# A change to a kernel

A Trainium2 kernel in raw Bass. Each change is traced through the code before it is run; then its result is given, and at the end why.

## The inputs

From the reference program:

~~~python
D_MODEL = 1024
BATCH = 1
SEQ = 256
DEPTH = 2
N_BRANCH = 4
BRANCH_WIDTH = 256
Q_BLOCK = 128
EPS = 1e-6
NEG_BIG = -1e30
DSA_HEADS = 4
DSA_HEAD_DIM = 64
DSA_Q_LATENT = 128
DSA_KV_LATENT = 128
IDX_HEADS = 8
IDX_DIM = 32
TOPK_MAX = 256
RWKV_HEADS = 4
RWKV_HEAD_DIM = 64
RWKV_LORA_W = 64
RWKV_LORA_A = 64
RWKV_LORA_G = 128
RWKV_GN_EPS = 64e-5
MLSTM_HEADS = 4
MLSTM_QK_DIM = 32
MLSTM_V_DIM = 64
MLSTM_CHUNK = 64
CONV_WIDTH = 4
GATE_SOFTCAP = 15.0
FOX_HEADS = 4
FOX_HEAD_DIM = 64
D_FF_DENSE = 2816
N_EXPERTS = 8
TOP_K_EXPERTS = 2
D_FF_EXPERT = 3584
N_DENSE_LAYERS = (DEPTH + 1) // 2
N_MOE_LAYERS = DEPTH // 2
DSA_SPLITS = (DSA_Q_LATENT, DSA_KV_LATENT, IDX_DIM, IDX_HEADS)
RWKV_WIDTH = RWKV_HEADS * RWKV_HEAD_DIM
RWKV_SPLITS = (RWKV_WIDTH, RWKV_WIDTH, RWKV_WIDTH, RWKV_LORA_W, RWKV_LORA_A, RWKV_LORA_G)
FOX_SPLITS = (FOX_HEADS * FOX_HEAD_DIM,) * 3 + (FOX_HEADS,)
GATE_SPLITS = (D_MODEL,) * N_BRANCH
D_IN = sum(GROUP_SPLITS)
~~~

The reference program's inputs, by name, type and shape:

~~~text
x: float32 [1, 256, 1024]
norm_mix_g: float32 [2, 1024]
w_in: float32 [2, 1024, 6964]
dsa_g_cq: float32 [2, 128]
dsa_g_ckv: float32 [2, 128]
dsa_g_kidx: float32 [2, 32]
dsa_w_uq: float32 [2, 128, 4, 128]
dsa_w_qidx: float32 [2, 128, 8, 32]
dsa_w_uv: float32 [2, 4, 128, 64]
rwkv_mu: float32 [2, 1024]
rwkv_w0: float32 [2, 256]
rwkv_w_up: float32 [2, 64, 256]
rwkv_a0: float32 [2, 256]
rwkv_a_up: float32 [2, 64, 256]
rwkv_g_up: float32 [2, 128, 256]
rwkv_k_k: float32 [2, 256]
rwkv_k_a: float32 [2, 256]
rwkv_r_k: float32 [2, 4, 64]
rwkv_ln_g: float32 [2, 256]
rwkv_ln_b: float32 [2, 256]
mlstm_conv_w: float32 [2, 4, 256]
mlstm_conv_b: float32 [2, 256]
mlstm_b_i: float32 [2, 4]
mlstm_b_f: float32 [2, 4]
mlstm_norm_g: float32 [2, 256]
fox_b_f: float32 [2, 4]
w_branch: float32 [2, 4, 256, 1024]
w_out: float32 [2, 1024, 1024]
norm_ffn_g: float32 [2, 1024]
ffn_w1: float32 [1, 1024, 2816]
ffn_w3: float32 [1, 1024, 2816]
ffn_w2: float32 [1, 2816, 1024]
moe_router: float32 [1, 1024, 8]
moe_w1: float32 [1, 8, 1024, 3584]
moe_w3: float32 [1, 8, 1024, 3584]
moe_w2: float32 [1, 8, 3584, 1024]
final_norm_g: float32 [1024]
~~~

## The kernel

This version passes the check below. Parts that the changes do not touch are left out, as marked.

~~~python
import numpy as np
import concourse.bass as bass
import concourse.mybir as mybir
F32 = mybir.dt.float32
F32R = mybir.dt.float32r
ALU = mybir.AluOpType
ACT = mybir.ActivationFunctionType
AX = mybir.AxisListType
P = 128
D = 1024
T = 256
TT = T // P
KC = D // P
LAYERS = 2
FF_DENSE = 2816
FF_EXPERT = 3584
EXPERTS = 8
# ... lines 18 to 34 left out
for _b, _n in enumerate(BRANCH_ORDER):
# ... lines 36 to 92 left out
EP_IN_BANK = [[n for n, b in EPISODES if b == k] for k in range(8)]
EP_NO = {n: EP_IN_BANK[b].index(n) for n, b in EPISODES}
# ... lines 95 to 99 left out
EXP_GROUPS = FF_EXPERT // 512
EXP_BLOCKS = FF_EXPERT // P
EXP_PIECES = 4 * EXP_GROUPS + EXP_BLOCKS // 2
# ... lines 103 to 109 stand in the diff
PLACE_RANK = [0, 4, 1, 5, 2, 6, 3, 7]
WIDE = [True, False, True, False, True, False, True, False]
HOLD = 96
THIRDS = HOLD // 32
PLACE_HOLDS = [HOLD if wide else P // 2 for wide in WIDE]
PLACE_MOST = [min(T, 2 * T // max(r, 1)) for r in PLACE_RANK]
OVER_PLACE = list(range(EXPERTS)) + [p for p in range(EXPERTS) if PLACE_MOST[p] > PLACE_HOLDS[p] + HOLD]
# ... lines 117 to 122 stand in the diff
    if n < PIECES:
        return EXPERT_SLOTS[(n - FIRST_EXPERT) % RING_EXPERT]
    return EXPERT_SLOTS[(n - PIECES) % RING_OVER]
RING_USES = []
for _n in range(PIECES + EXP_PIECES):
    RING_USES.append(1 + sum(ring_slot(_m) == ring_slot(_n) for _m in range(_n)))
SPLIT_GROUPS = [s for s in SCHEDULE if s in GROUPS or s.startswith("out")]
FIRST_OF = {}
# ... lines 131 to 150 left out
    at, out = 0, {}
# ... lines 152 to 158 left out
SMALL, N_SMALL = _columns([("w_uq", 512), ("w_qidx", 256), ("w_uv", 256), ("wa_up", 256), ("g_up", 256), ("router", 64),
# ... lines 160 to 166 left out
        at, n = CONST[name]
# ... lines 168 to 193 left out
def build(nc, x_in, stream, small_in, row_in, const_in, final_in, out):
    sems = {}
    def sem(name):
        if name not in sems:
            sems[name] = nc.alloc_semaphore(name)
        return sems[name]
    def sb(name, shape):
        return nc.alloc_sbuf_tensor(name, shape, F32)
    x = sb("resid", [P, TT, D])
    xn = sb("xn", [P, TT, D])
    small = sb("smalls", [P, N_SMALL])
# ... lines 205 to 207 left out
    place_i = nc.alloc_sbuf_tensor("place_i", [P, EXPERTS + OVERS], mybir.dt.int32)
    slab_at = -(-nc.sbuf_base // 32) * 32
    SLAB = (nc.sbuf_top - slab_at) // 32 * 8
    nc.alloc_sbuf_tensor("slab", [P, SLAB], F32)
    placed = [0]
    def place(name, shape, dtype):
        n = int(np.prod(shape[1:]))
        t = nc.alloc_sbuf_tensor_at(name, shape, dtype, offset=slab_at + 4 * placed[0])
        placed[0] += -(-n // 8) * 8
        assert placed[0] <= SLAB, (name, placed[0], SLAB)
        return t
    def both(name, shape):
        at = placed[0]
        plain = place(name, shape, F32)
        placed[0] = at
# ... lines 223 to 231 left out
    ARENA = SLAB - arena_at
    arena, arena_r = both("arena", [P, ARENA])
    placed[0] = placed_hT
    hT = place("hT", [P, KC, T], F32)
    placed[0] = arena_at
    high_dense = place("high_dense", [P, HIGH_DENSE - HIGH_MIX, PIECE], F32R)
    denseT_h = place("denseT_h", [P, DENSE_BLOCKS, T], F32R)
    denseT_l = place("denseT_l", [P, DENSE_BLOCKS, T], F32R)
    dsil = place("dsil", [P, 4, T], F32)
# ... lines 241 to 248 stand in the diff
    experts_at = placed[0] - arena_at
    def raw(n):
        i = ring_slot(n)
        if i < RING:
            return ring_a[:, i, :]
        return ring_b[:, i - RING, :] if i < RING + HIGH_MIX else ring_c[:, i - RING - HIGH_MIX, :]
# ... lines 255 to 259 left out
    def piece_in(n):
        return sem(f"piece{ring_slot(n)}_in")
    pb = [nc.alloc_psum_tensor(f"bank{i}", [P, 512], F32) for i in range(8)]
    ROUNDED = ("negtri", "pick", "ident")
    def c_(name):
        at, n = CONST[name]
        return const_r[:, at:at + n].bitcast(F32) if name in ROUNDED else const[:, at:at + n]
    def exact(name):
        at, n = CONST[name]
        return const_r[:, at:at + n]
    def s_(l, name):
        at, n = SMALL[name]
        return small[:, at:at + n]
    def r_(l, name):
        at, n = ROW[name]
        return row[:, at:at + n]
    top = [0]
    def area(*shape):
        n = int(np.prod(shape))
        a = arena[:, top[0]:top[0] + n]
        top[0] += n
        assert top[0] <= ARENA, top[0]
        if len(shape) == 2:
            a = a.rearrange("p (a b) -> p a b", a=shape[0])
        if len(shape) == 3:
            a = a.rearrange("p (a b c) -> p a b c", a=shape[0], b=shape[1])
        if len(shape) == 4:
            a = a.rearrange("p (a b c d) -> p a b c d", a=shape[0], b=shape[1], c=shape[2])
        return a
# ... lines 289 to 321 left out
    top[0] = shared
# ... lines 323 to 343 left out
    Ys, Yc, Yq = Wf, t0, cml
    rwkv_top = top[0]
    top[0] = max(attn_top, rwkv_top)
# ... lines 347 to 355 stand in the diff
    rtmp = area(TT, 64)
    over = area(8)
    of_expert = area(8, EXPERTS)
    of_place = area(8, EXPERTS + OVERS + 1)
    sits = area(EXPERTS, EXPERTS)
# ... lines 361 to 368 stand in the diff
        return pb[EP_BANK[name]]
    def full(eng, l, name):
        b = EP_BANK[name]
        eng.wait_ge(sem(f"bank{b}_full"), l * len(EP_IN_BANK[b]) + EP_NO[name] + 1)
    def drained(eng, l, name):
        b = EP_BANK[name]
        eng.wait_ge(sem(f"bank{b}_free"), l * len(EP_IN_BANK[b]) + EP_NO[name] + 1)
    def freed(name):
        return sem(f"bank{EP_BANK[name]}_free")
    def begin(eng, l, name):
        b = EP_BANK[name]
        before = l * len(EP_IN_BANK[b]) + EP_NO[name]
        if before:
            eng.wait_ge(sem(f"bank{b}_free"), before)
# ... lines 383 to 386 left out
    def tsl(tt):
        return slice(tt * P, tt * P + P)
# ... lines 389 to 391 left out
    def _(sp):
        sp.dma_start(x[:, :, :], x_in.rearrange("b (t p) d -> p (b t) d", p=P)).then_inc(sem("x_in"), 16)
        sp.dma_start(const[:, :], const_in).then_inc(sem("const_in"), 16)
        def load(n, before, i=None, step=0):
            src = stream[n] if i is None else stream[bass.ds(i * step + n, 1)].rearrange("a p n -> (a p) n")
            if before is not None:
                sp.wait_ge(sem("piece_used"), before + 1 if i is None else i * step + (before + 1))
            sp.dma_start(raw(n), src).then_inc(piece_in(n), 16)
        load(0, None)
        sp.dma_start(small[:, :], small_in[0]).then_inc(sem("small0_in"), 16)
        load(1, None)
        sp.dma_start(row[:, :], row_in[0:1, :].broadcast_to([P, N_ROW])).then_inc(sem("row0_in"), 16)
# ... lines 404 to 406 left out
        with sp.Fori(0, rounds) as i:
            for s in range(RING):
                load(RING + s, s, i, RING)
        for n in range(RING * (rounds + 1), FIRST_EXPERT):
            load(n, n - RING)
# ... lines 412 to 434 stand in the diff
                for j in range(EXP_PIECES):
                    load_placed(expert, j, PIECES + j, PIECES + j - RING_OVER, e)
        for tt in range(TT):
            sp.wait_ge(sem("out_ready"), tt + 1)
            sp.dma_start(out.rearrange("b (t p) d -> p (b t) d", p=P)[:, tt, :], xn[:, tt, :]).then_inc(sem("out_stored"), 16)
        sp.wait_ge(sem("out_stored"), 16 * TT)
    @block.tensor
    def _(pe):
        mm = nc.tensor.matmul
        pend = [0]
        ident = c_("ident")
        def smm(o, lhsT, rhs, start, stop):
            ins = mm(o, lhsT, rhs, start=start, stop=stop)
            if pend[0]:
                ins.then_inc(sem("piece_used"), pend[0])
                pend[0] = 0
            return ins
        def arrived(n, e=None):
            uses = 16 * RING_USES[n]
            pe.wait_ge(piece_in(n), uses if e is None else e * (16 * EXP_PIECES // RING_OVER) + uses)
# ... lines 455 to 463 left out
        def hparts(k, cols=slice(0, T)):
            return hT_h[:, k, cols], hT_l[:, k, cols]
        def fm_part(o, n0, kk, at, width, first=True, last=True):
            is_split(n0 + kk)
            for k in range(4):
                _, ins = parts(o, wparts(n0 + kk, k, 512, slice(at, at + width)), hparts(4 * kk + k),
                               first and kk == 0 and k == 0, last and kk == 1 and k == 3)
            return ins
        def tm_part(o, n0, kk, tt, at=0, width=512, first=True, last=True):
            is_split(n0 + kk)
            for k in range(4):
                _, ins = parts(o, hparts(4 * kk + k, tsl(tt)), wparts(n0 + kk, k, 512, slice(at, at + width)),
# ... lines 476 to 478 left out
        def quarter(l, step):
            q = quarters.get((l, step), 0)
            quarters[l, step] = q + 1
            n0 = FIRST_OF[l, step]
# ... lines 483 to 500 left out
                ins.then_inc(sem("piece_used"), 1)
# ... lines 502 to 705 left out
            def turn(ep, src):
                begin(pe, l, ep)
                for tt in range(TT):
                    for blk in range(2):
                        ins = nc.tensor.transpose(bank(ep)[:, tt * 256 + blk * P:tt * 256 + blk * P + P], src(blk, tt), ident)
                ins.then_inc(filled(ep), 1)
# ... lines 712 to 914 left out
        def dense():
            drained(pe, 0, "norm_ffn1")
            for g in range(DENSE_GROUPS):
                base = 0 if g % 2 else 4
                blocks = range(4 * g, min(4 * g + 4, DENSE_BLOCKS))
                for w in range(2):
                    n0 = FIRST_DENSE + 4 * g + 2 * w
                    for b in blocks:
                        if w == 0 and b >= 8:
                            pe.wait_ge(sem("dense_mul"), b - 7)
                        for k in range(KC):
# ... lines 926 to 930 left out
                            first, last = parts(pb[base + b % 4][:, w * T:w * T + T], wparts(n0 + k // 4, k % 4, 512, slice(c, c + P)),
                                                (hT_h[:, k, :], hT_l[:, k, :]), k == 0, k == KC - 1)
                            if b == blocks[-1] and k == 4:
                                first.then_inc(sem("piece_used"), 1)
# ... lines 935 to 937 left out
            for c in range(DENSE_BLOCKS // 2):
# ... lines 939 to 943 left out
                for tt in range(TT):
                    for k in range(2):
                        b = 2 * c + k
                        for half in range(2):
                            _, last = parts(pb[4 + 2 * tt + half][:, :], (denseT_h[:, b, tsl(tt)], denseT_l[:, b, tsl(tt)]),
# ... lines 949 to 958 left out
        def route():
# ... lines 960 to 967 left out
            mm(pb[5][:, 0:E1], c_("before"), took[:, 0, :], start=True, stop=True)
            mm(pb[5][:, E1:2 * E1], c_("ones")[:, 0:P], took[:, 0, :], start=True, stop=False)
# ... lines 970 to 998 stand in the diff
                    for q in range(4):
                        ins = smm(pb[bank0 + r // 2][32 * q:32 * q + 32, 256 * (r % 2):256 * (r % 2) + 256],
# ... lines 1001 to 1094 stand in the diff
        done = [0]
        def link(ins):
            done[0] += 1
            ins.then_inc(sem("act_chain"), 1)
            act_e.wait_ge(sem("act_chain"), done[0])
        def split_hi(n, used=None):
            act_e.wait_ge(piece_in(n), 16 * RING_USES[n])
            if used is not None:
                act_e.wait_ge(sem("piece_used"), used + 1)
            a(high(n), raw(n), ACT.Copy).then_inc(sem("split_hi"), 1)
# ... lines 1105 to 1299 left out
        for l in range(LAYERS):
            for s in SCHEDULE:
                following = next_split(l, s) if s in SPLIT_GROUPS else None
# ... lines 1303 to 1311 left out
            if l == 0:
# ... lines 1313 to 1318 left out
                def dense_high(g):
                    for b in range(4 * g, min(4 * g + 4, DENSE_BLOCKS)):
                        act_e.wait_ge(sem("dense_mul"), b + 1)
                        a(denseT_h[:, b, :], dsil[:, b % 4, :], ACT.Copy).then_inc(sem("dense_high"), 1)
# ... lines 1323 to 1329 left out
                        dense_high(g - 1)
        act_e.wait_ge(sem("top2_gap"), 1)
        a(rtmp[:, :, 34:35], rtmp[:, :, 33:34], ACT.Exp).then_inc(sem("top2_exp"), 1)
# ... lines 1333 to 1352 stand in the diff
                for q in range(2, 4):
# ... lines 1354 to 1384 stand in the diff
            link(a(hT_flat[tt], x[:, tt, :], ACT.Square, accum_out=stat[:, tt:tt + 1]))
            a(stat[:, 2 + tt:3 + tt], stat[:, tt:tt + 1], ACT.Sqrt, bias=c_("eps"), scale=1.0 / D).then_inc(sem("norm_std"), 1)
    @block.vector
    def _(ve):
        v = nc.vector
        done = [0]
        def link(ins):
            done[0] += 1
            ins.then_inc(sem("vec_chain"), 1)
            ve.wait_ge(sem("vec_chain"), done[0])
        def tt_(o, i0, i1, op):
            return v.tensor_tensor(o, i0, i1, op)
        def ts(o, i0, s1, op0, s2=None, op1=ALU.bypass):
            return v.tensor_scalar(o, i0, s1, s2, op0, op1)
# ... lines 1399 to 1430 left out
        def row_max(l, eps, max_sem, nmax):
            for i, ep in enumerate(eps):
                tt = i // 2
                full(ve, l, ep)
                first = 2 * (i % 2) if ep[0] == "d" else i % 2
# ... lines 1436 to 1815 left out
        for tt in range(TT):
# ... lines 1817 to 1827 left out
        for tt in range(TT):
# ... lines 1829 to 1836 left out
        for tt in range(TT):
            ins = tt_(rtmp[:, tt, 0:8], took[:, tt, 0:8], rtmp[:, tt, 56:64], ALU.subtract)
        link(ins)
        for tt in range(TT):
            ins = ts(weight[:, tt, 0:8], rtmp[:, tt, 0:8], rtmp[:, tt, 37:38], ALU.mult)
        link(ins)
        for tt in range(TT):
            ins = stt(weight[:, tt, 0:8], rtmp[:, tt, 56:64], rtmp[:, tt, 36:37], weight[:, tt, 0:8], ALU.mult, ALU.add)
        link(ins)
        ve.wait_ge(sem("ranks"), 1)
        link(v.tensor_copy(rank[:, :, :], pb[5][:, 0:2 * E1].rearrange("p (t e) -> p t e", t=TT)))
        def places():
# ... lines 1849 to 1852 left out
            v.tensor_copy(of_expert[:, 6, :], c_("iota")[:, 0:EXPERTS])
# ... lines 1854 to 1863 left out
            v.tensor_copy(place_i[:, 0:EXPERTS], of_place[:, 6, 0:EXPERTS]).then_inc(sem("placed"), 1)
# ... lines 1865 to 1868 left out
        g_ffn = s_(1, "g_ffn")
        def overs():
            link(v.tensor_copy(of_place[:, :, EXPERTS:2 * EXPERTS], of_place[:, :, 0:EXPERTS]))
            for i in range(EXPERTS, OVERS):
                at = EXPERTS + i
                ins = v.tensor_copy(of_place[:, :, at:at + 1], of_place[:, :, OVER_PLACE[i]:OVER_PLACE[i] + 1])
            if OVERS > EXPERTS:
                link(ins)
# ... lines 1877 to 1911 stand in the diff
                ve.wait_ge(sem(tag + "scattered"), s * 4 + (2 * tt + half + 1))
                tt_(x[:, tt, cols], x[:, tt, cols], pb[4 + half][:, :], ALU.add).then_inc(sem(tag + "added"), 1)
# ... lines 1914 to 1958 stand in the diff
        for tt in range(TT):
            ve.wait_ge(sem("norm_std"), TT * 2 * LAYERS + tt + 1)
            link(v.reciprocal(stat[:, 4 + tt:5 + tt], stat[:, 2 + tt:3 + tt]))
            stt(xn[:, tt, :], x[:, tt, :], stat[:, 4 + tt:5 + tt], final_g, ALU.mult, ALU.mult).then_inc(sem("out_ready"), 1)
    @block.gpsimd
    def _(gp):
        lt = LQ.rearrange("p h t n -> p (h t) n")[:, :, 0:P]
        lvl = c_("level").rearrange("p (a b) -> p a b", a=6)
        for l in range(LAYERS):
            if l == 0:
                gp.wait_ge(sem("const_in"), 16)
            else:
                drained(gp, l - 1, "norm_ffn3")
                gp.dma_start(small[:, :], small_in[l]).then_inc(sem(f"small{l}_in"), 16)
                gp.dma_start(row[:, :], row_in[l:l + 1, :].broadcast_to([P, N_ROW])).then_inc(sem(f"row{l}_in"), 16)
            drained(gp, l, "rLT3")
            for j in range(1, 6):
                if j >= 3:
                    full(gp, l, f"rZ{j - 2}_1")
                for cs in CHUNKS:
                    ins = nc.gpsimd.tensor_tensor(levd[j % 2][cs, :, :], lt[cs, :, cs], lvl[cs, j:j + 1, :].broadcast_to([64, 8, 64]), ALU.mult)
                ins.then_inc(sem("rw_level"), 1)
        drained(gp, 1, "out1b")
        gp.dma_start(final_g, final_in.broadcast_to([P, D])).then_inc(sem("final_in"), 16)
    ctx_block.__exit__(None, None, None)
def lay_out(inputs):
    f = {k: np.ascontiguousarray(a) for k, a in inputs.items()}
    pieces = np.zeros((PIECES, P, PIECE), np.float32)
    def columns(n, w):
        v = w.reshape(2, 4, P, w.shape[1]).transpose(0, 2, 1, 3)
        pieces[n:n + 2].reshape(2, P, 4, 512)[:, :, :, :w.shape[1]] = v
# ... lines 1990 to 2020 left out
    small = np.zeros((LAYERS, P, N_SMALL), np.float32)
    def put(l, name, value, rows_=slice(None)):
        at, width = SMALL[name]
# ... lines 2024 to 2034 left out
        for name, src in (("w0", "rwkv_w0"), ("a0", "rwkv_a0"), ("k_k", "rwkv_k_k"), ("k_a", "rwkv_k_a"),
                          ("r_k", "rwkv_r_k"), ("ln_g", "rwkv_ln_g"), ("ln_b", "rwkv_ln_b"), ("conv_b", "mlstm_conv_b")):
            put(l, name, f[src][l].reshape(2, P).T)
        put(l, "conv_w", f["mlstm_conv_w"][l].reshape(8, P).T)
        for at, src in ((0, "mlstm_b_i"), (32, "mlstm_b_f"), (64, "fox_b_f")):
# ... lines 2040 to 2054 left out
~~~

## The check

Each version is built for the chip and then run in the instruction-level simulator with its race detector on. The run must end, and the outputs must be finite and agree with the reference within bounds. A version can fail by a data race, a semaphore race, a deadlock, NaN or inf, wrong values, a read of memory that it has not written, or a refusal by the build. The simulator fills memory that was never written with NaN and refuses most reads of bytes that still belong to an earlier tile.

## Change 1, to the kernel above

~~~diff
--- before.py
+++ after.py
@@ -103,7 +103,7 @@
 FIRST_DENSE = MIX_PIECES
 FIRST_EXPERT = 2 * MIX_PIECES + DENSE_PIECES
 PIECES = FIRST_EXPERT + EXPERTS * EXP_PIECES
-RING, RING_EXPERT, RING_OVER = 5, 17, 14
+RING, RING_EXPERT, RING_OVER = 5, 16, 14
 HIGH_MIX, HIGH_DENSE = 2, 4
 assert EXP_PIECES % RING_OVER == 0
 EXPERT_SLOTS = [(FIRST_EXPERT + i) % RING for i in range(RING)] + list(range(RING, RING_EXPERT))
@@ -117,6 +117,28 @@
 OVER_FROM = PLACE_HOLDS + [PLACE_HOLDS[p] + HOLD for p in OVER_PLACE[EXPERTS:]]
 assert all(PLACE_MOST[p] <= f + HOLD for p, f in list(zip(OVER_PLACE, OVER_FROM))[EXPERTS:])
 OVERS = len(OVER_PLACE)
+UP, DOWN = "up", "down"
+TURNS = []
+for _p in range(EXPERTS // 2):
+    _lead = 4 if _p == 0 else 0
+    _wide = [(UP, True, g) for g in range(EXP_GROUPS)] + [(DOWN, True, g) for g in range(EXP_GROUPS)]
+    _narrow = [(UP, False, g) for g in range(EXP_GROUPS)] + [(DOWN, False, g) for g in range(EXP_GROUPS)]
+    _pair = _wide[:_lead]
+    for _w, _n in zip(_wide[_lead:] + [None] * _lead, _narrow):
+        _pair += [_t for _t in ((_n, _w) if _lead else (_w, _n)) if _t]
+    TURNS.append(_pair)
+AHEAD = 16
+TURN_AT, TURN_UP = [], []
+_at = _up = 0
+for _pair in TURNS:
+    TURN_AT.append([])
+    TURN_UP.append([])
+    for _kind, _, _ in _pair:
+        TURN_AT[-1].append(_at)
+        TURN_UP[-1].append(_up)
+        _at += 4 if _kind == UP else 2
+        _up += _kind == UP
+PAIR_UPS = 2 * EXP_GROUPS
 def ring_slot(n):
     if n < FIRST_EXPERT:
         return n % RING
@@ -241,8 +263,8 @@
     placed[0] = placed_high
     ring_b = place("ring_b", [P, HIGH_MIX, PIECE], F32)
     hsel = place("hsel", [P, KC, HOLD], F32)
+    hsel_n = place("hsel_n", [P, KC, P // 2], F32)
     actT = place("actT", [P, EXP_BLOCKS, HOLD], F32)
-    pickT = place("pickT", [P, T], F32)
     assert placed[0] <= arena_at
     placed[0] = arena_at
     ring_c = place("ring_c", [P, RING_EXPERT - RING - HIGH_MIX, PIECE], F32)
@@ -347,9 +369,10 @@
     mtmp = area(512)
     top[0] = experts_at
     sil, act = (area(2, 128 * THIRDS) for _ in range(2))
-    pick = area(TT, HOLD)
-    pickg = area(TT, P)
-    yexp = area(D)
+    actT_n = area(EXP_BLOCKS, P // 2)
+    pick, pickg, pick_n, pickg_n = area(TT, HOLD), area(TT, HOLD), area(TT, P // 2), area(TT, P)
+    pickT, pickT_n = area(T), area(T)
+    yexp, yexp_n = area(D), area(512)
     rank = area(TT, EXPERTS + 1)
     took = area(TT, EXPERTS + 1)
     weight = area(TT, EXPERTS + 1)
@@ -361,8 +384,9 @@
     placing = yexp[:, 0:512].rearrange("p (q a e) -> p q a e", q=8, a=EXPERTS)
     outranks = yexp[:, 512:512 + EXPERTS * EXPERTS].rearrange("p (a e) -> p a e", a=EXPERTS)
     key, ranked = over[:, 0:8], rtmp[:, 0, 0:8]
-    assert top[0] <= ARENA - D
-    final_g = arena[:, ARENA - D:ARENA]
+    assert top[0] <= ARENA
+    assert [SMALL[w][0] for w in ("w_uq", "w_qidx", "w_uv")] == [0, 512, 768] and SMALL["w_uv"][1] == 256
+    final_g = small[:, 0:D]
     def bank2(name, n=T):
         return pb[EP_BANK[name]][:, :].rearrange("p (a b) -> p a b", a=512 // n)
     def bank(name):
@@ -412,23 +436,28 @@
         def load_placed(p, j, n, before, e=None):
             if before is not None:
                 sp.wait_ge(sem("piece_used"), before + 1 if e is None else e * EXP_PIECES + (before + 1))
-            sp.dma_start(raw(n), stream[bass.ds(p * EXP_PIECES + (FIRST_EXPERT + j), 1)].rearrange("a p n -> (a p) n"))\
-              .then_inc(piece_in(n), 16)
-        for n in range(FIRST_EXPERT, FIRST_EXPERT + RING - 1):
-            load(n, n - RING)
-        drained(sp, 1, "out1b")
-        for n in range(FIRST_EXPERT + RING - 1, FIRST_EXPERT + EXP_PIECES):
-            load(n, n - RING_EXPERT if n >= FIRST_EXPERT + RING_EXPERT else None)
-        sp.wait_ge(sem("placed"), 1)
-        for i in range(1, EXPERTS):
-            expert = sp.value_load(place_i[0:1, i:i + 1], min_val=0, max_val=EXPERTS - 1)
-            for j in range(EXP_PIECES):
-                n = FIRST_EXPERT + i * EXP_PIECES + j
-                load_placed(expert, j, n, n - RING_EXPERT)
+            src = stream[FIRST_EXPERT + j] if p is None else stream[bass.ds(p * EXP_PIECES + (FIRST_EXPERT + j), 1)].rearrange("a p n -> (a p) n")
+            sp.dma_start(raw(n), src).then_inc(piece_in(n), 16)
+        for p, pair in enumerate(TURNS):
+            experts = [None, None]
+            if p:
+                experts = [sp.value_load(place_i[0:1, 2 * p + i:2 * p + i + 1], min_val=0, max_val=EXPERTS - 1) for i in range(2)]
+            for t, (kind, wide, g) in enumerate(pair):
+                for i in range(4 if kind == UP else 2):
+                    m = TURN_AT[p][t] + i
+                    n = FIRST_EXPERT + m
+                    if m == RING - 1:
+                        drained(sp, 1, "out1b")
+                    if m == AHEAD:
+                        sp.wait_ge(sem("placed"), 1)
+                        experts[1] = sp.value_load(place_i[0:1, 1:2], min_val=0, max_val=EXPERTS - 1)
+                    before = n - RING if m < RING - 1 else n - RING_EXPERT if m >= RING_EXPERT else None
+                    load_placed(experts[0 if wide else 1], 4 * g + i if kind == UP else 4 * EXP_GROUPS + 2 * g + i, n, before)
         sp.wait_ge(sem("over_known"), 1)
         more = sp.value_load(over_i[0:1, 0:1], min_val=0, max_val=1)
         with sp.If(more > 0):
-            sp.wait_ge(sem("main_down"), EXPERTS)
+            sp.wait_ge(sem("main_down"), EXPERTS // 2)
+            sp.wait_ge(sem("main_down_n"), EXPERTS // 2)
             sp.wait_ge(sem("over_placed"), 1)
             with sp.Fori(0, OVERS) as e:
                 expert = sp.value_load(place_i[0:1, bass.ds(e + EXPERTS, 1)], min_val=0, max_val=EXPERTS - 1)
@@ -970,29 +999,26 @@
             mm(pb[5][:, E1:2 * E1], c_("before"), took[:, 1, :], start=False, stop=True)
             mm(pb[5][:, 2 * E1:3 * E1], c_("ones")[:, 0:P], took[:, 0, :], start=True, stop=False)
             mm(pb[5][:, 2 * E1:3 * E1], c_("ones")[:, 0:P], took[:, 1, :], start=False, stop=True).then_inc(sem("ranks"), 1)
-        def gather(tag, wide):
+        def gather(tag, wide, bank0, chosen):
             width = HOLD if wide else P // 2
-            for b in range(2):
-                for j in range(4):
-                    k = 4 * b + j
-                    for tt in range(TT):
-                        ins = mm(pb[2 + b][:, j * width:j * width + width], xn[:, tt, k * P:k * P + P], pick[:, tt, 0:width],
-                                 start=tt == 0, stop=tt == 1)
-                ins.then_inc(sem(tag + "gathered"), 1)
-            width = HOLD if wide else P
+            here = 4 if wide else KC
+            for k in range(KC):
+                at = k % here * width
+                for tt in range(TT):
+                    ins = mm(pb[bank0 + k // here][:, at:at + width], xn[:, tt, k * P:k * P + P], chosen[:, tt, :],
+                             start=tt == 0, stop=tt == 1)
+                if k % here == here - 1:
+                    ins.then_inc(sem(tag + "gathered"), 1)
+        def turn_weights(tag, bank_, at, chosen):
+            width = chosen.shape[2]
             for tt in range(TT):
-                ins = nc.tensor.transpose(pb[7][0:width, tsl(tt)], pickg[:, tt, 0:width], ident)
-            ins.then_inc(sem(tag + "gathered"), 1)
-        def scatter(tag, s, wide, tt):
-            for half in range(2):
-                if tt == 1:
-                    pe.wait_ge(sem(tag + "added"), s * 4 + (half + 1))
-                if wide:
-                    ins = mm(pb[4 + half][:, :], pickT[0:HOLD, tsl(tt)], yexp[0:HOLD, half * 512:half * 512 + 512], start=True, stop=True)
-                else:
-                    hs = slice(64 * half, 64 * half + 64)
-                    ins = mm(pb[4 + half][:, :], pickT[hs, tsl(tt)], yexp[hs, 0:512], start=True, stop=True)
-                ins.then_inc(sem(tag + "scattered"), 1)
+                ins = nc.tensor.transpose(pb[bank_][0:width, at + tt * P:at + tt * P + P], chosen[:, tt, :], ident)
+            ins.then_inc(sem(tag + "turned_weights"), 1)
+        def scatter_wide(half, tt, alone):
+            return mm(pb[4 + half][:, :], pickT[0:HOLD, tsl(tt)], yexp[0:HOLD, half * 512:half * 512 + 512], start=True, stop=alone)
+        def scatter_narrow(half, tt):
+            hs = slice(64 * half, 64 * half + 64)
+            return mm(pb[4 + half][:, :], pickT_n[hs, tsl(tt)], yexp_n[hs, :], start=False, stop=True)
         def side_by_side(bank0, lhsT, rhs, wide, first, last):
             if wide:
                 for r in range(THIRDS):
@@ -1001,94 +1027,152 @@
                                   lhsT[:, 32 * r:32 * r + 32], rhs[:, 256 * q:256 * q + 256], first and r % 2 == 0, last and r != 0)
             else:
                 for half in range(2):
-                    ins = smm(pb[bank0][64 * half:64 * half + 64, :], lhsT[:, 0:64], rhs[:, 512 * half:512 * half + 512], first, last)
+                    ins = smm(pb[bank0][64 * half:64 * half + 64, :], lhsT, rhs[:, 512 * half:512 * half + 512], first, last)
             return ins
-        def up(tag, first, wide, k, g, e):
-            if g >= 2:
-                pe.wait_ge(sem(tag + "act"), k * EXP_GROUPS + (g - 1))
+        def up(tag, n0, wide, bank0, e=None):
+            chosen = hsel if wide else hsel_n
             for c in range(KC):
-                n = first + 4 * g + c // 2
+                n = n0 + c // 2
                 if c % 2 == 0:
                     arrived(n, e)
-                ins = side_by_side(2 * (g % 2), hsel[:, c, :], raw(n).rearrange("p (k n) -> p k n", k=2)[:, c % 2, :],
+                ins = side_by_side(bank0, chosen[:, c, :], raw(n).rearrange("p (k n) -> p k n", k=2)[:, c % 2, :],
                                    wide, c == 0, c == KC - 1)
                 if c == KC - 1:
                     ins.then_inc(sem(tag + "up"), 1)
                     pend[0] = 1
                 elif c % 2:
                     ins.then_inc(sem("piece_used"), 1)
-        def turn(tag, wide, k, g):
-            pe.wait_ge(sem(tag + "act"), k * EXP_GROUPS + (g + 1))
+        def turn(tag, wide, i):
+            for j in range(THIRDS if wide else 2):
+                ins = nc.tensor.transpose(pb[6][:, j * P:j * P + P], act[:, i, j * P:j * P + P], ident)
+            ins.then_inc(sem(tag + "turned"), 1)
+        def down(tag, n0, wide, g, e=None):
+            for i in range(2):
+                n = n0 + i
+                arrived(n, e)
+                for k in range(2):
+                    b = 4 * g + 2 * i + k
+                    at = b if wide else 4 * (b // 4) + 2 * (b % 2) + b % 4 // 2
+                    ins = side_by_side(4 if wide else 7, (actT if wide else actT_n)[:, at, :],
+                                       raw(n).rearrange("p (k n) -> p k n", k=2)[:, k, :], wide, b == 0, b == EXP_BLOCKS - 1)
+                if i == 0:
+                    ins.then_inc(sem("piece_used"), 1)
+            if g == EXP_GROUPS - 1:
+                ins.then_inc(sem(tag + "down" if wide else tag + "down_n"), 1)
+                pend[0] = 1
+            else:
+                ins.then_inc(sem("piece_used"), 1)
+        def scatter_pair(p, tt):
+            for half in range(2):
+                if tt == 1:
+                    pe.wait_ge(sem("main_added"), p * 4 + half + 1)
+                scatter_wide(half, tt, False)
+                scatter_narrow(half, tt).then_inc(sem("main_scattered"), 1)
+        def yexp_ready(p):
+            pe.wait_ge(sem("main_yexp"), p + 1)
+            pe.wait_ge(sem("main_yexp_more"), p + 1)
+            pe.wait_ge(sem("main_yexp_n"), p + 1)
+        def gather_pair(p):
+            pe.wait_ge(sem("main_pick"), p + 1)
+            if p:
+                pe.wait_ge(sem("main_act"), p * PAIR_UPS)
+                pe.wait_ge(sem("main_pickT"), p)
+            gather("main_", True, 0, pick)
+            gather("main_", False, 2, pick_n)
+            turn_weights("main_", 3, 0, pickg)
+            turn_weights("main_", 3, T, pickg_n)
+        def experts_pair(p):
+            last_up = max(t for t, turn_ in enumerate(TURNS[p]) if turn_[0] == UP)
+            for t, (kind, wide, g) in enumerate(TURNS[p]):
+                n0, u = FIRST_EXPERT + TURN_AT[p][t], TURN_UP[p][t]
+                if kind == UP:
+                    if g == 0:
+                        pe.wait_ge(sem("main_hsel" if wide else "main_hsel_n"), p + 1)
+                    if u == 1:
+                        pe.wait_ge(sem("main_hsel_n"), 1)
+                        pe.wait_ge(sem("main_pickT"), 1)
+                    if u >= 2:
+                        pe.wait_ge(sem("main_act"), u - 1)
+                    up("main_", n0, wide, 2 * (u % 2))
+                else:
+                    if g == 0 and wide and p:
+                        pe.wait_ge(sem("main_added"), 4 * p)
+                    if g == 0 and not wide and p:
+                        pe.wait_ge(sem("main_yexp_n"), p)
+                    done = 1 + [(k, w, j) for _, (k, w, j) in enumerate(TURNS[p]) if k == UP].index((UP, wide, g)) + p * PAIR_UPS
+                    pe.wait_ge(sem("main_actT"), done)
+                    down("main_", n0, wide, g)
+                if t and TURNS[p][t - 1][0] == UP:
+                    before = TURN_UP[p][t - 1]
+                    pe.wait_ge(sem("main_act"), before + 1)
+                    if before:
+                        pe.wait_ge(sem("main_actT"), before)
+                    turn("main_", TURNS[p][t - 1][1], before % 2)
+                if p and t < TT:
+                    if t == 0:
+                        yexp_ready(p - 1)
+                    scatter_pair(p - 1, t)
+                if t == last_up + 1 and p + 1 < len(TURNS):
+                    gather_pair(p + 1)
+        def over_gather():
+            gather("over_", True, 2, pick)
+            turn_weights("over_", 7, 0, pickg)
+        def over_scatter(s, tt):
+            for half in range(2):
+                if tt == 1:
+                    pe.wait_ge(sem("over_added"), s * 4 + (half + 1))
+                scatter_wide(half, tt, True).then_inc(sem("over_scattered"), 1)
+        def over_turn(k, g):
+            pe.wait_ge(sem("over_act"), k * EXP_GROUPS + (g + 1))
             if g >= 1:
-                pe.wait_ge(sem(tag + "actT"), k * EXP_GROUPS + g)
-            for j in range(THIRDS if wide else 2):
-                ins = nc.tensor.transpose(pb[6][:, j * P:j * P + P], act[:, g % 2, j * P:j * P + P], ident)
-            ins.then_inc(sem(tag + "turned"), 1)
-        def down(tag, first, wide, k, e):
-            for c in range(EXP_BLOCKS // 2):
-                n = first + 4 * EXP_GROUPS + c
-                arrived(n, e)
-                if c % 2 == 0:
-                    pe.wait_ge(sem(tag + "actT"), k * EXP_GROUPS + (c // 2 + 1))
-                for i in range(2):
-                    b = 2 * c + i
-                    at = b if wide else 4 * (b // 4) + 2 * (b % 2) + b % 4 // 2
-                    ins = side_by_side(4, actT[:, at, :], raw(n).rearrange("p (k n) -> p k n", k=2)[:, i, :],
-                                       wide, b == 0, b == EXP_BLOCKS - 1)
-                if c < EXP_BLOCKS // 2 - 1:
-                    ins.then_inc(sem("piece_used"), 1)
-            ins.then_inc(sem(tag + "down"), 1)
-            pend[0] = 1
-        def yexp_ready(tag, s, wide, o):
-            pe.wait_ge(sem(tag + "yexp"), s + 1)
-            if wide:
-                pe.wait_ge(sem(tag + "yexp_more"), o + 1)
-        def expert(tag, first, wide, before, after, k, s, o, e=None):
-            pe.wait_ge(sem(tag + "hsel"), k + 1)
-            up(tag, first, wide, k, 0, e)
-            if s is not None:
-                yexp_ready(tag, s, before, o)
-                scatter(tag, s, before, 0)
-            up(tag, first, wide, k, 1, e)
-            turn(tag, wide, k, 0)
-            if s is not None:
-                scatter(tag, s, before, 1)
-            for g in range(2, EXP_GROUPS):
-                up(tag, first, wide, k, g, e)
-                turn(tag, wide, k, g - 1)
-            if after is not None:
-                pe.wait_ge(sem(tag + "pick"), k + 2)
-                pe.wait_ge(sem(tag + "pickT"), k + 1)
-                gather(tag, after)
-            turn(tag, wide, k, EXP_GROUPS - 1)
-            if s is not None:
-                pe.wait_ge(sem(tag + "added"), s * 4 + 4)
-            down(tag, first, wide, k, e)
+                pe.wait_ge(sem("over_actT"), k * EXP_GROUPS + g)
+            turn("over_", True, g % 2)
+        def over_yexp(s):
+            pe.wait_ge(sem("over_yexp"), s + 1)
+            pe.wait_ge(sem("over_yexp_more"), s + 1)
+        def over_expert(e):
+            pe.wait_ge(sem("over_hsel"), e + 1)
+            for g in range(EXP_GROUPS):
+                if g >= 2:
+                    pe.wait_ge(sem("over_act"), e * EXP_GROUPS + (g - 1))
+                up("over_", PIECES + 4 * g, True, 2 * (g % 2), e)
+                if g:
+                    over_turn(e, g - 1)
+                if g < TT:
+                    if g == 0:
+                        over_yexp(e)
+                    over_scatter(e, g)
+            pe.wait_ge(sem("over_pick"), e + 2)
+            pe.wait_ge(sem("over_pickT"), e + 1)
+            over_gather()
+            over_turn(e, EXP_GROUPS - 1)
+            pe.wait_ge(sem("over_added"), e * 4 + 4)
+            for g in range(EXP_GROUPS):
+                pe.wait_ge(sem("over_actT"), e * EXP_GROUPS + (g + 1))
+                down("over_", PIECES + 4 * EXP_GROUPS + 2 * g, True, g, e)
         route()
-        pe.wait_ge(sem("main_pick"), 1)
-        gather("main_", WIDE[0])
-        for i in range(EXPERTS):
-            expert("main_", FIRST_EXPERT + i * EXP_PIECES, WIDE[i], WIDE[i - 1] if i else None,
-                   WIDE[i + 1] if i + 1 < EXPERTS else None, i, i - 1 if i else None, sum(WIDE[:i - 1]) if i else None)
-        yexp_ready("main_", EXPERTS - 1, WIDE[-1], sum(WIDE[:-1]))
+        gather_pair(0)
+        for p in range(len(TURNS)):
+            experts_pair(p)
+        yexp_ready(len(TURNS) - 1)
         for tt in range(TT):
-            scatter("main_", EXPERTS - 1, WIDE[-1], tt)
+            scatter_pair(len(TURNS) - 1, tt)
         pe.wait_ge(sem("over_known"), 1)
         more = pe.value_load(over_i[0:1, 0:1], min_val=0, max_val=1)
         with pe.If(more > 0):
             pe.wait_ge(sem("over_ready"), 1)
             pe.wait_ge(sem("over_pick"), 1)
-            gather("over_", True)
+            over_gather()
             for half in range(2):
                 ins = mm(pb[4 + half][:, :], yexp[:, 0:P], yexp[:, 0:512], start=True, stop=True)
             ins.then_inc(sem("over_down"), 1)
             pend[0] = 1
             with pe.Fori(0, OVERS) as e:
-                expert("over_", PIECES, True, True, True, e, e, e, e)
+                over_expert(e)
             pend[0] = 0
-            yexp_ready("over_", OVERS, True, OVERS)
+            over_yexp(OVERS)
             for tt in range(TT):
-                scatter("over_", OVERS, True, tt)
+                over_scatter(OVERS, tt)
     @block.scalar
     def _(act_e):
         a = nc.scalar.activation
@@ -1333,20 +1417,16 @@
         def sides(at, wide, w):
             cols = pb[at][:, :].rearrange("p (a w n) -> p a w n", a=2, w=2)[:, :, w, :]
             return [(slice(0, 256), cols)] + ([(slice(256, 384), pb[at + 1][:, w * P:w * P + P].unsqueeze(1))] if wide else [])
-        def silu(tag, wide, k, g):
-            act_e.wait_ge(sem(tag + "up"), k * EXP_GROUPS + (g + 1))
-            if g >= 2:
-                act_e.wait_ge(sem(tag + "act"), k * EXP_GROUPS + (g - 1))
-            for to, cols in sides(2 * (g % 2), wide, 0):
-                ins = a(sil[:, g % 2, to].rearrange("p (a n) -> p a n", n=P), cols, ACT.Silu)
+        def silu(tag, wide, i):
+            for to, cols in sides(2 * i, wide, 0):
+                ins = a(sil[:, i, to].rearrange("p (a n) -> p a n", n=P), cols, ACT.Silu)
             ins.then_inc(sem(tag + "silu"), 1)
-        def turned(tag, wide, k, g):
-            act_e.wait_ge(sem(tag + "turned"), k * EXP_GROUPS + (g + 1))
+        def turned(tag, wide, g):
             if wide:
                 a(actT[:, 4 * g:4 * g + 4, :].rearrange("p b (r n) -> p r b n", r=THIRDS),
                   pb[6][:, 0:P * THIRDS].rearrange("p (r b n) -> p r b n", r=THIRDS, b=4), ACT.Copy).then_inc(sem(tag + "actT"), 1)
             else:
-                a(actT[:, 4 * g:4 * g + 4, 0:64], pb[6][:, 0:256].rearrange("p (b n) -> p b n", b=4), ACT.Copy).then_inc(sem(tag + "actT"), 1)
+                a(actT_n[:, 4 * g:4 * g + 4, :], pb[6][:, 0:256].rearrange("p (b n) -> p b n", b=4), ACT.Copy).then_inc(sem(tag + "actT"), 1)
         def yexp_more(tag, s):
             act_e.wait_ge(sem(tag + "down"), s + 1)
             for r in range(THIRDS):
@@ -1354,31 +1434,47 @@
                     ins = a(yexp[32 * r:32 * r + 32, 256 * q:256 * q + 256],
                             pb[4 + r // 2][32 * q:32 * q + 32, 256 * (r % 2):256 * (r % 2) + 256], ACT.Copy)
             ins.then_inc(sem(tag + "yexp_more"), 1)
-        def expert(tag, wide, before, k, s):
-            if before:
-                yexp_more(tag, s)
-            for g in range(EXP_GROUPS + 1):
-                if g >= 1:
-                    silu(tag, wide, k, g - 1)
-                if g >= 2:
-                    turned(tag, wide, k, g - 2)
-                if g == 2:
-                    if s is not None:
-                        act_e.wait_ge(sem(tag + "scattered"), s * 4 + 4)
-                    act_e.wait_ge(sem(tag + "gathered"), k * 3 + 3)
-                    width = HOLD if wide else P
-                    a(pickT[0:width, :], pb[7][0:width, 0:T], ACT.Copy).then_inc(sem(tag + "pickT"), 1)
-            turned(tag, wide, k, EXP_GROUPS - 1)
-        for i in range(EXPERTS):
-            expert("main_", WIDE[i], WIDE[i - 1] if i else None, i, i - 1 if i else None)
-        if WIDE[-1]:
-            yexp_more("main_", EXPERTS - 1)
+        def weights_in(p):
+            act_e.wait_ge(sem("main_turned_weights"), 2 * p + 2)
+            a(pickT[0:HOLD, :], pb[3][0:HOLD, 0:T], ACT.Copy)
+            a(pickT_n, pb[3][:, T:2 * T], ACT.Copy).then_inc(sem("main_pickT"), 1)
+        weights_in(0)
+        for p, pair in enumerate(TURNS):
+            if p:
+                yexp_more("main_", p - 1)
+            for t, (kind, wide, g) in enumerate(pair):
+                u = TURN_UP[p][t]
+                if kind == UP:
+                    act_e.wait_ge(sem("main_up"), u + 1)
+                    if u >= 2:
+                        act_e.wait_ge(sem("main_act"), u - 1)
+                    silu("main_", wide, u % 2)
+                if t and pair[t - 1][0] == UP:
+                    act_e.wait_ge(sem("main_turned"), TURN_UP[p][t - 1] + 1)
+                    turned("main_", pair[t - 1][1], pair[t - 1][2])
+                if p and t == TT:
+                    act_e.wait_ge(sem("main_scattered"), 4 * p)
+                    weights_in(p)
+        yexp_more("main_", len(TURNS) - 1)
         act_e.wait_ge(sem("over_known"), 1)
         more = act_e.value_load(over_i[0:1, 0:1], min_val=0, max_val=1)
         with act_e.If(more > 0):
             act_e.wait_ge(sem("over_ready"), 1)
             with act_e.Fori(0, OVERS) as e:
-                expert("over_", True, True, e, e)
+                yexp_more("over_", e)
+                for g in range(EXP_GROUPS + 1):
+                    if g < EXP_GROUPS:
+                        act_e.wait_ge(sem("over_up"), e * EXP_GROUPS + (g + 1))
+                        if g >= 2:
+                            act_e.wait_ge(sem("over_act"), e * EXP_GROUPS + (g - 1))
+                        silu("over_", True, g % 2)
+                    if g >= 1:
+                        act_e.wait_ge(sem("over_turned"), e * EXP_GROUPS + g)
+                        turned("over_", True, g - 1)
+                    if g == 2:
+                        act_e.wait_ge(sem("over_scattered"), e * 4 + 4)
+                        act_e.wait_ge(sem("over_turned_weights"), e + 1)
+                        a(pickT[0:HOLD, :], pb[7][0:HOLD, 0:T], ACT.Copy).then_inc(sem("over_pickT"), 1)
             yexp_more("over_", OVERS)
         for tt in range(TT):
             act_e.wait_ge(sem("x_fed"), TT + tt + 1)
@@ -1877,35 +1973,39 @@
             v.tensor_copy(place_i[:, EXPERTS:EXPERTS + OVERS], of_place[:, 6, EXPERTS:EXPERTS + OVERS]).then_inc(sem("over_placed"), 1)
             link(tt_(of_place[:, 0:2, EXPERTS:EXPERTS + OVERS], of_place[:, 0:2, EXPERTS:EXPERTS + OVERS],
                      c_("over_from").unsqueeze(1).broadcast_to([P, TT, OVERS]), ALU.subtract))
-        def choose(tag, wide, at):
+        def choose(wide, at):
             iota = c_("iota")[:, 0:HOLD if wide else 64]
-            width = HOLD if wide else 64
             for tt in range(TT):
                 ranks, tooks, weights = (of_place[:, q + tt, at] for q in (0, 2, 4))
-                ts(pick[:, tt, 0:width], iota, ranks, ALU.is_equal, tooks, ALU.mult)
+                ts((pick if wide else pick_n)[:, tt, :], iota, ranks, ALU.is_equal, tooks, ALU.mult)
                 if wide:
-                    ins = ts(pickg[:, tt, 0:width], iota, ranks, ALU.is_equal, weights, ALU.mult)
+                    ins = ts(pickg[:, tt, :], iota, ranks, ALU.is_equal, weights, ALU.mult)
                 else:
-                    ins = ts(pickg[:, tt, :].rearrange("p (a b) -> p a b", a=2), iota.unsqueeze(1).broadcast_to([P, 2, 64]),
+                    ins = ts(pickg_n[:, tt, :].rearrange("p (a b) -> p a b", a=2), iota.unsqueeze(1).broadcast_to([P, 2, 64]),
                              ranks, ALU.is_equal, weights, ALU.mult)
-            ins.then_inc(sem(tag + "pick"), 1)
-        def hsel_in(tag, wide, k):
-            width = HOLD if wide else 64
+            return ins
+        def hsel_wide(tag, bank0):
             for b in range(2):
-                ve.wait_ge(sem(tag + "gathered"), k * 3 + (b + 1))
-                ins = tt_(hsel[:, 4 * b:4 * b + 4, 0:width], pb[2 + b][:, 0:4 * width].rearrange("p (a b) -> p a b", a=4),
-                          g_ffn[:, 4 * b:4 * b + 4].unsqueeze(2).broadcast_to([P, 4, width]), ALU.mult)
+                ins = tt_(hsel[:, 4 * b:4 * b + 4, :], pb[bank0 + b][:, 0:4 * HOLD].rearrange("p (a b) -> p a b", a=4),
+                          g_ffn[:, 4 * b:4 * b + 4].unsqueeze(2).broadcast_to([P, 4, HOLD]), ALU.mult)
             ins.then_inc(sem(tag + "hsel"), 1)
-        def yexp_in(tag, s, wide):
+        def hsel_pair(p):
+            ve.wait_ge(sem("main_gathered"), 3 * p + 2)
+            hsel_wide("main_", 0)
+            ve.wait_ge(sem("main_gathered"), 3 * p + 3)
+            tt_(hsel_n[:, :, :], pb[2][:, :].rearrange("p (a b) -> p a b", a=KC), g_ffn.unsqueeze(2).broadcast_to([P, KC, 64]), ALU.mult)\
+                .then_inc(sem("main_hsel_n"), 1)
+        def yexp_in(tag, s):
             ve.wait_ge(sem(tag + "down"), s + 1)
-            if wide:
-                for r in range(THIRDS):
-                    for q in range(2):
-                        ins = v.tensor_copy(yexp[32 * r:32 * r + 32, 256 * q:256 * q + 256],
-                                            pb[4 + r // 2][32 * q:32 * q + 32, 256 * (r % 2):256 * (r % 2) + 256])
-            else:
-                ins = v.tensor_copy(yexp[:, 0:512], pb[4][:, :])
+            for r in range(THIRDS):
+                for q in range(2):
+                    ins = v.tensor_copy(yexp[32 * r:32 * r + 32, 256 * q:256 * q + 256],
+                                        pb[4 + r // 2][32 * q:32 * q + 32, 256 * (r % 2):256 * (r % 2) + 256])
             ins.then_inc(sem(tag + "yexp"), 1)
+        def yexp_pair(p):
+            yexp_in("main_", p)
+            ve.wait_ge(sem("main_down_n"), p + 1)
+            v.tensor_copy(yexp_n, pb[7][:, :]).then_inc(sem("main_yexp_n"), 1)
         def add(tag, s, tt):
             for half in range(2):
                 cols = slice(half * 512, half * 512 + 512)
@@ -1914,45 +2014,56 @@
         def sides(at, wide, w):
             cols = pb[at][:, :].rearrange("p (a w n) -> p a w n", a=2, w=2)[:, :, w, :]
             return [(slice(0, 256), cols)] + ([(slice(256, 384), pb[at + 1][:, w * P:w * P + P].unsqueeze(1))] if wide else [])
-        def gate_up(tag, wide, k, g):
-            ve.wait_ge(sem(tag + "silu"), k * EXP_GROUPS + (g + 1))
-            for to, cols in sides(2 * (g % 2), wide, 1):
-                ins = tt_(act[:, g % 2, to].rearrange("p (a n) -> p a n", n=P), sil[:, g % 2, to].rearrange("p (a n) -> p a n", n=P), cols, ALU.mult)
+        def gate_up(tag, wide, i):
+            for to, cols in sides(2 * i, wide, 1):
+                ins = tt_(act[:, i, to].rearrange("p (a n) -> p a n", n=P), sil[:, i, to].rearrange("p (a n) -> p a n", n=P), cols, ALU.mult)
             ins.then_inc(sem(tag + "act"), 1)
-        def expert(tag, wide, before, k, s, following):
-            hsel_in(tag, wide, k)
-            if s is not None:
-                yexp_in(tag, s, before)
-            for g in range(1, EXP_GROUPS + 1):
-                gate_up(tag, wide, k, g - 1)
-                if s is not None and g <= TT:
-                    add(tag, s, g - 1)
-                if g == 4:
-                    following()
-        def choose_place(i):
-            if i < EXPERTS:
-                choose("main_", WIDE[i], slice(i, i + 1))
+        def choose_pair(p):
+            choose(True, slice(2 * p, 2 * p + 1))
+            choose(False, slice(2 * p + 1, 2 * p + 2)).then_inc(sem("main_pick"), 1)
+        def choose_over(at):
+            choose(True, bass.ds(at, 1)).then_inc(sem("over_pick"), 1)
         places()
-        choose_place(0)
+        choose_pair(0)
         overs()
-        for i in range(EXPERTS):
-            expert("main_", WIDE[i], WIDE[i - 1] if i else None, i, i - 1 if i else None, lambda: choose_place(i + 1))
-        yexp_in("main_", EXPERTS - 1, WIDE[-1])
+        hsel_pair(0)
+        for p, pair in enumerate(TURNS):
+            if p:
+                yexp_pair(p - 1)
+            for t, (kind, wide, g) in enumerate(pair):
+                if kind == UP:
+                    ve.wait_ge(sem("main_silu"), TURN_UP[p][t] + 1)
+                    gate_up("main_", wide, TURN_UP[p][t] % 2)
+                if p and t < TT:
+                    add("main_", p - 1, t)
+                if t == 8 and p + 1 < len(TURNS):
+                    ve.wait_ge(sem("main_turned_weights"), 2 * p + 2)
+                    choose_pair(p + 1)
+            if p + 1 < len(TURNS):
+                hsel_pair(p + 1)
+        yexp_pair(len(TURNS) - 1)
         for tt in range(TT):
-            add("main_", EXPERTS - 1, tt)
+            add("main_", len(TURNS) - 1, tt)
         more = ve.value_load(over_i[0:1, 0:1], min_val=0, max_val=1)
         with ve.If(more > 0):
-            ve.wait_ge(sem("main_added"), 4 * EXPERTS)
-            def choose_over(at):
-                choose("over_", True, bass.ds(at, 1))
+            ve.wait_ge(sem("main_added"), 2 * EXPERTS)
             v.memset(yexp[:, :], 0.0).then_inc(sem("over_ready"), 1)
             choose_over(EXPERTS)
             with ve.Fori(0, OVERS) as e:
-                expert("over_", True, True, e, e, lambda: choose_over(ve.snap(e + (EXPERTS + 1))))
-            yexp_in("over_", OVERS, True)
+                ve.wait_ge(sem("over_gathered"), e * 2 + 2)
+                hsel_wide("over_", 2)
+                yexp_in("over_", e)
+                for g in range(EXP_GROUPS):
+                    ve.wait_ge(sem("over_silu"), e * EXP_GROUPS + (g + 1))
+                    gate_up("over_", True, g % 2)
+                    if g < TT:
+                        add("over_", e, g)
+                    if g == 3:
+                        choose_over(ve.snap(e + (EXPERTS + 1)))
+            yexp_in("over_", OVERS)
             for tt in range(TT):
                 add("over_", OVERS, tt)
-        ve.wait_ge(sem("main_added"), 4 * EXPERTS)
+        ve.wait_ge(sem("main_added"), 2 * EXPERTS)
         for tt in range(TT):
             v.tensor_copy(stat[:, 136 + tt:137 + tt], c_("one")).then_inc(sem("x_fed"), 1)
         ve.wait_ge(sem("final_in"), 16)
~~~

### Trace

1. Hunks in order.
 - RING_EXPERT goes from 17 to 16.
 - TURNS, TURN_AT, TURN_UP, AHEAD=16 and PAIR_UPS=14 are new.
 - hsel_n enters the high region and pickT leaves it.
 - The arena gains actT_n, pick_n, pickg_n, pickT, pickT_n and yexp_n; final_g moves to `small[:, 0:D]`.
 - SP loads by turn.
 - PE: a wide and a narrow expert are interleaved. Gather uses banks 0,1,2, weight transposes 3, ups 0-3, turns 6, wide down 4,5, narrow down 7, scatter 4,5. New semaphores are hsel_n, down_n, yexp_n and turned_weights.
 - ACT: weights_in, silu, turned and yexp_more follow the turns.
 - DVE: choose_pair, hsel_pair, yexp_pair; the main_added total becomes 16.

2. Turn lists. EXP_GROUPS=7 and EXP_PIECES=42. Pair 0 is W0-W3, N0, W4, N1, W5, N2, W6, N3, Wd0, N4, Wd1, N5, Wd2, N6, Wd3, Nd0, Wd4, Nd1, Wd5, Nd2, Wd6, Nd3-Nd6: 28 turns. Later pairs are W0,N0,...,W6,N6,Wd0,Nd0,...,Wd6,Nd6. Each pair takes 14*4+14*2=84 pieces, so the total is 336 = 8*42, and PIECES agrees.

3. SP. m=0..3 wait for n-5. m=4 waits for `drained(sp, 1, "out1b")`. m=5..15 use fresh slots, and m>=16 waits for n-16, the same slot's previous user. m=16 is N0's first piece, exactly where `experts[1]` is loaded after `placed`. The wide expert of pair 0 stays None and reads the fixed `stream[FIRST_EXPERT + j]`, as place 0 did before. Over pieces: slot j's last user is m=320+j, while the wait covers m=322+j, which is later. 42 is divisible by 14, so `arrived` still counts 48 per e. Closed.

4. piece_used. `up` increments at c=1,3,5 and leaves pend=1 for the next smm. `down` increments after each piece except the last of g=6, which sets pend. Could the delay starve SP? The next smm needs piece n+1, whose load waits only for n-15, so no. In both side_by_side forms the first matmul carries pend and a later one the other increment.

5. Space. The high region grows by 512-256=256 words. With ring_b 4096, hsel 768, hsel_n 512 and actT 2688 it is 8064 words if PIECE is 2048, as the (2, P, 4, 512) reshape shows. Its end is set by left-out lines.
 The arena adds 1792+320+512+512=3136 words. It regains 1024 (final_g) and 2048 (one slot), so it needs 64 words (256 bytes) of earlier slack. The total cannot be checked against ARENA, because `arena_at` is left out.

6. final_g over small columns 0..1023. The assert pins w_uq, w_qidx and w_uv to that range (512+256+256). g_ffn and router lie elsewhere. The gpsimd DMA waits for out1b of layer 1; the mixing matmuls precede it, and the Trainium skill (TensorE) states that MATMULs complete in program order. The DVE reads it after final_in.

7. Gather for pair 0. Bank 0,1: 4*96=384 columns each; bank 2: 8*64=512; bank 3: 2*128 at 0 and at 256. Each accumulation group closes before the next start in its bank. main_gathered gets 2+1=3 and turned_weights 2, matching `3 * p + 2`, `3 * p + 3` and `2 * p + 2`. W0 writes 0,1 after main_hsel>=1. W1 writes 2,3 after hsel_n>=1 and pickT>=1. N0 has u=4, with hsel_n already waited.

8. Up banks. Up u waits main_act>=u-1, so gate_up of u-2 has read its bank, and silu before it. For pair 1, W0 has u=14 and banks 0,1; N0 has u=15 and bank 2 only. Is bank 3 overwritten before weights_in(1) reads it? Wide turns have even u in every later pair, so bank 3 stays untouched until gather_pair(2), which waits main_pickT>=2. gather_pair(1) at t=17 waits main_act>=14, freeing 0-3.

9. sil, act and bank 6. silu(u) waits act>=u-1, so gate_up has read sil[u%2]. gate_up(u+2) follows up(u+2), which PE issues after turn(u), always in the next t; thus act is not overwritten early. turn(u) waits act>=u+1 and actT>=u. In pair 0, u=10 is turned at t=11 and u=13 at t=17, with ACT waiting u+1 in the same order. A first question, whether u=13 is turned before Nd6 needs it: Nd6 is t=27, so yes.

10. Down. The `done` index for pair 0's Wd0 is 1. For pair 3's Nd6 it is 14+42=56, and 56 turns have been issued by then. Accumulation across turns in 4,5 and in 7 is broken by nothing: scatters occur at t=0,1 only, turns use 6 and gathers 0-3. The first wide down waits main_added>=4p; the first narrow down waits yexp_n>=p.

11. Scatter. The wide matmul has start=True and the narrow one start=False on the same 128 partitions and 512 columns, so the narrow result adds where bits were just set. Could the row tiles collide? The Trainium skill (PSUM) reports collisions between different row tiles of one tiling mode. Here the wide one uses rows 0-95 and the narrow one 0-63 or 64-127, which overlap in row groups 0-1 or 2. The skill gives no explicit case for mixed sizes, so a small doubt remains. Counts: 4 scattered and 4 added per pair, so tt=1 waits 4p+1 and 4p+2; the last is 16 = 2*EXPERTS.

12. Cross-engine cycle. In pair 1, t=0: PE up W0, then yexp_ready(0). DVE runs hsel_pair(1), yexp_pair(0), then gate_up. ACT runs yexp_more(0), then silu. PE's scatter tt=1 waits for adds that DVE issues after the first gate_up, whose up is already issued. ACT's weights_in(1) waits scattered>=4, met at PE t=1. No cycle appears. yexp reads on DVE use quadrants 0,1 and on ACT 2,3 of banks 4,5, so they do not collide.

13. pick, pickg and copies. choose_pair(p+1) at t=8 waits turned_weights>=2p+2, the last PE read of all four. hsel is rewritten only after the next gather, behind every up. pickT is rewritten after scattered>=4p. The final scatter lacks its own pickT>=4 wait; yexp_more>=4 comes from ACT after weights_in(3), and ScalarE is strict FIFO. actT_n is rewritten at t=2 of the next pair, after PE has passed Nd6.

14. Over path. The gather is 2 increments and DVE waits 2e+2; turned_weights is 1 and ACT waits e+1. The gather into banks 2,3 follows over_act for g=5. Bank 7 was freed by main_yexp_n>=4. SP waits both down semaphores at 4. over_pick e+2 comes from g==3. The counts close.

15. Operands. yexp_n, pickT_n and actT_n are fp32 arena views with matching shapes. hsel_n is [P,8,64] against bank 2 as 8x64. No GpSimd or DMA operand is in PSUM. Both SBUF inputs of gate_up start at partition 0.

16. Weighing. No fault is found. The riskiest new access is the reuse of bank 3 for both weight transposes and pair 0's wide ups, closed by `pe.wait_ge(sem("main_pickT"), 1)` at u==1 and by the even parity later. What remains is the unseen 64-word arena slack and the mixed-tile accumulation. The forecast is a pass.

Verdict before the run: it passes the check (chance of passing: 83 in 100).

### Result

The version passed the check.

## Why change 1 passed

A near version deadlocked:

~~~text
DeadlockException: Deadlock detected!
simulate(): machine quiescent with 5 timeline(s) still parked — deadlock:
  The program has branches, so an instruction said to be still to come may never run.
  Core 0: PL is stuck at I-18656 (DMACopy, kernel.py:2094): piece_used (Sem109) is 442 and must be >= 443. PE I-14164 (Matmult, kernel.py:477) would have added 1, but PE has gone past it and it hasn't run.
  Core 0: ACT is stuck at I-18664 (EventSemaphore, just after kernel.py:1483): barrier_Pool_Activation_PE_DVE_SP_release (Sem97) is 0 and must be >= 1. PL I-18673 (EventSemaphore) would add 4, but comes 4 instructions after I-18656, where PL is stuck.
[cut]
~~~

From that version to this one:

~~~diff
--- before.py
+++ after.py
@@ -386,7 +386,6 @@
     key, ranked = over[:, 0:8], rtmp[:, 0, 0:8]
     assert top[0] <= ARENA
-    final_g = ring_c[:, RING_EXPERT - RING - HIGH_MIX - 1, 0:D]
-    LAST_USE = max(m for m in range(EXPERTS * EXP_PIECES) if m % RING_EXPERT == RING_EXPERT - 1)
-    assert RING_OVER < RING_EXPERT
+    assert [SMALL[w][0] for w in ("w_uq", "w_qidx", "w_uv")] == [0, 512, 768] and SMALL["w_uv"][1] == 256
+    final_g = small[:, 0:D]
     def bank2(name, n=T):
         return pb[EP_BANK[name]][:, :].rearrange("p (a b) -> p a b", a=512 // n)
@@ -2091,5 +2090,5 @@
                     ins = nc.gpsimd.tensor_tensor(levd[j % 2][cs, :, :], lt[cs, :, cs], lvl[cs, j:j + 1, :].broadcast_to([64, 8, 64]), ALU.mult)
                 ins.then_inc(sem("rw_level"), 1)
-        gp.wait_ge(sem("piece_used"), FIRST_EXPERT + LAST_USE + 1)
+        drained(gp, 1, "out1b")
         gp.dma_start(final_g, final_in.broadcast_to([P, D])).then_inc(sem("final_in"), 16)
     ctx_block.__exit__(None, None, None)
~~~

The easiest place to break is the end of the main phase, where the count of used pieces lags by one. `down` at `g == EXP_GROUPS - 1` sets `pend[0] = 1`, and only the next `smm` carries that increment. After the last pair the PE runs `scatter_pair`, which uses plain `mm`. The next `smm` lies inside `with pe.If(more > 0):`, in `over_expert`. Without overflow, `piece_used` therefore stops one short.

The near version put `final_g` in the last ring slot and waited for `FIRST_EXPERT + LAST_USE + 1`. With 336 main pieces and 16 slots, `LAST_USE` is 335 (20*16+15), the very last piece. The message gives 442 against 443, so `FIRST_EXPERT` is 107. The PE matmul it names has been passed without running; it is likely that `smm` in the branch not taken. ACT waits on the barrier behind PL.

This version keeps the lagging increment but has no unconditional waiter for it. `drained(gp, 1, "out1b")` guards the load, and `final_g = small[:, 0:D]` overlays `w_uq`, `w_qidx` and `w_uv`, as the assert pins. The last main load waits for 442-16+1 = 427. SP's over load j=13 does need 443, but only inside the same condition, and over piece 0 needs just 430, so the first over `smm` can supply it. These rules come from the code.

The trace in hindsight. The forecast was right. Step 6 decided the new `final_g` place and its wait; steps 3 and 4 got the ring counts right. Step 4 asked only about SP and did not note that the last main increment has no `smm` after it unless the over branch runs.

Step 15 is false in "Both SBUF inputs of gate_up": it has one SBUF input, `sil`; the other, `cols`, is a view of `pb`, in PSUM.

Step 6 rested on left-out mixing code for the readers of those small columns, and step 5 on the unseen ARENA. The result settles that the build accepts the space and that the simulator accepts step 11's wide and narrow accumulation. It does not settle that mix of row tiles on a chip.

To carry over. When a buffer's reuse is guarded by a count whose last increment is deferred to a later instruction, check that this instruction runs on every path, including when a conditional block is skipped.
